# A change to a kernel

A Trainium2 kernel in raw Bass. Each change is traced through the code before it is run; then its result is given, and at the end why.

## The inputs

From the reference program:

~~~python
D_MODEL = 1024
BATCH = 1
SEQ = 256
DEPTH = 2
N_MIXERS = 2
N_EVEN = (DEPTH + 1) // 2
N_ODD = DEPTH // 2
ALPHA = (2.0 * DEPTH) ** 0.25
BETA_INIT = (8.0 * DEPTH) ** -0.25
LN_EPS = 1e-5
GDN_K_HEADS = 4
GDN_V_HEADS = 8
GDN_HEAD_K = 128
GDN_HEAD_V = 128
GDN_KDIM = GDN_K_HEADS * GDN_HEAD_K
GDN_VDIM = GDN_V_HEADS * GDN_HEAD_V
GDN_CONV = 4
GDN_CHUNK = 64
GDN_QKV = 2 * GDN_KDIM + GDN_VDIM
GDN_IN = GDN_QKV + GDN_VDIM + 2 * GDN_V_HEADS
GDN_EPS = 1e-6
SWA_Q_HEADS = 16
SWA_KV_HEADS = 2
SWA_GROUP = SWA_Q_HEADS // SWA_KV_HEADS
SWA_HEAD_DIM = 64
SWA_WINDOW = 128
SWA_BLOCK = 128
SWA_QDIM = SWA_Q_HEADS * SWA_HEAD_DIM
SWA_KVDIM = SWA_KV_HEADS * SWA_HEAD_DIM
SWA_IN = SWA_QDIM + 2 * SWA_KVDIM
REL_BUCKETS = 32
REL_MAX_DIST = 128
FFN_DIM = 2816
N_EXPERTS = 8
TOP_K = 2
EXPERT_DIM = 3584
N_HEADS = 8
HEAD_DIM = 128
ATTN_WIDTH = N_HEADS * HEAD_DIM
IDX_HEADS = 16
IDX_DIM = 64
TOPK_MAX = 256
Q_BLOCK = 128
D_RNN = 1408
RNN_BLOCKS = 16
CONV_WIDTH = 4
LRU_C = 8.0
def setup_inputs(seed=0):
    out = dict(first_inputs(seed))
    for name, value in second_inputs(seed + 1).items():
        if name != "x":
            out[name + "_2"] = value
    return out
def setup_inputs(seed=0):
    import zlib
    import numpy as np
    out = dict(_drawn_inputs(seed))
    spreads = {}
    factors = {'a_norm_w': 4.74,
     'b_b_in': 3.161,
     'b_sinks': 3.87,
     'norm_g_2': 3.681,
     'conv_b_2': 3.017,
     'b_rg_2': 8.0,
     'b_ig_2': 8.0,
     'final_g_2': 2.776}
    for name, (base, spread) in spreads.items():
        noise = np.random.default_rng([zlib.crc32(name.encode()), seed]).standard_normal(out[name].shape)
        drawn = base * np.exp(spread * noise) if base else spread * noise
        out[name] = __import__('jax').numpy.asarray(drawn.astype(out[name].dtype))
    for name, factor in factors.items():
        out[name] = (out[name] * factor).astype(out[name].dtype)
    return out
~~~

## The kernel

This version passes the check below. Parts that the changes do not touch are left out, as marked.

~~~python
from contextlib import ExitStack
import concourse.bass as bass
from concourse import mybir
from concourse.alu_op_type import AluOpType as ALU
F32 = mybir.dt.float32
F32R = mybir.dt.float32r
I32 = mybir.dt.int32
U32 = mybir.dt.uint32
ACT = mybir.ActivationFunctionType
ALL = slice(None)
AX_X = mybir.AxisListType.X
T = 256
D = 1024
# ... lines 14 to 18 left out
PIECES = 5
MORE_PIECES = 9
# ... lines 21 to 25 left out
C_ID, C_ONE, C_ROTA, C_ROTI, C_TRIL, C_LT, C_IOTA = range(7)
# ... lines 27 to 32 left out
SHARED = {
    "pe_start": ("par", "band"),
    "pe_norms": ("g_sums", "sums"),
    "pe_turned": ("k_turned", "v_turned"),
    "pe_decay": ("kk", "kq", "g_rows", "g_split", "kx"),
    "pe_inverse": ("inv_t", "inv_a", "inv", "inv_y", "inv_c", "w"),
# ... lines 39 to 45 stand in the diff
    "pe_o_expert": ("o_gathered", "o_p_picked", "o_h_turned", "o_y_half", "o_spread"),
    "act_hi": ("hi_x", "hi_merge", "ga_hi", "hr_hi"),
    "act_gates": ("b_exp", "rk", "g_exp", "a_exp", "ln", "kds", "egc", "fac", "lam_exp", "sin", "cos", "top2_exp"),
# ... lines 49 to 58 left out
    "act_expert": ("hi_g", "pt", "sg", "hi_h", "y_hi"),
    "act_o_expert": ("o_hi_g", "o_pt", "o_sg", "o_hi_h", "o_y_hi"),
    "dve_lo": ("lo_x", "lo_merge", "ga_lo", "hr_lo"),
# ... lines 62 to 64 left out
    "dve_inverse": ("tm", "upd", "tt"),
    "dve_chunks": ("o_z", "o_ss", "o_gated", "v_rows", "s_rows"),
# ... lines 67 to 73 stand in the diff
    "pool_attention": ("sink",),
    "pool_rnn": ("rnn_tap", "rnn_part", "rnn_xc"),
# ... lines 76 to 82 stand in the diff
class Signals:
    def __init__(self, nc, ctx):
        self.nc, self.ctx, self.sems, self.count, self.value, self.dry = nc, ctx, {}, {}, {}, True
    def sem(self, name):
        name = FAMILY.get(name, name)
# ... lines 88 to 90 left out
    def up(self, name, *key, by=1):
        family = FAMILY.get(name, name)
        n = self.count[family] = self.count.get(family, 0) + by
        self.value[name, key] = n
        return self.sem(name), by
# ... lines 96 to 99 left out
    def at(self, name, *key):
        if self.dry:
            return self.sem(name), 1
        return self.sem(name), self.value[name, key] if key or name != "dve" else self.count[name]
# ... lines 104 to 140 left out
        self.chunks, self.pieces, self.order, self.limit = [], [], [], limit
# ... lines 142 to 160 left out
        self.after = {None: []}
# ... lines 162 to 193 left out
def v3(ap, a):
    return ap.rearrange("p (a b) -> p a b", a=a)
def v4(ap, a, b):
    return ap.rearrange("p (a b c) -> p a b c", a=a, b=b)
def sl(pair, *idx):
    return tuple(x[idx] for x in pair)
# ... lines 200 to 208 left out
def _program(nc, ctx, p, out):
    S = Signals(nc, ctx)
    up, at = S.up, S.at
# ... lines 212 to 214 left out
    parts_ = sbuf("parts", [128, PIECES, 2, 1024], F32R)
    cols_ = sbuf("cols", [128, 2, 8 * T], F32R)
# ... lines 217 to 220 left out
    bank = [ctx.enter_context(nc.psum_tensor(f"bank{i}", [128, 512], F32)) for i in range(8)]
# ... lines 222 to 224 left out
        at = 0
    def take(n):
        a = Stack.at
        Stack.at += n
        assert Stack.at <= WORK, Stack.at
        return work[:, a:a + n]
    consts = take(7 * 128)
    X = v3(take(2 * D), 2)
    XT_both = v3(cols_[:, :, :].rearrange("p a b -> p (a b)"), 8)
# ... lines 234 to 237 left out
    LT = take(24)
    eps = {"ln": LT[:, 16:17], "h": LT[:, 17:18]}
    base = Stack.at
    def C(k):
        return consts[:, k * 128:(k + 1) * 128]
    ident, ones = C(C_ID), C(C_ONE)
# ... lines 244 to 253 left out
    Stack.at = base
# ... lines 255 to 288 left out
    N1.S, N1.KR = heads(X[:, 0, :]), heads(X[:, 1, :])
    N1.OT = XT
    N1.NW = heads(N1.qk.rearrange("p a b -> p (a b)")[:, 0:1024])
    N1.gb, N1.P = v3(tt_flat, 2), v3(kq_flat, 2)
# ... lines 293 to 307 left out
    Stack.at = base
    N2.gb = v3(take(2 * D), 2)
    N2.sg, N2.up = v3(take(2 * T), 2), v3(take(2 * T), 2)
    N2.P, N2.junk = v3(take(2 * D), 2), take(D)
# ... lines 312 to 316 left out
    Stack.at = base
    N3.qT = v3(take(8 * T), 8)
    N3.kd = v3(take(2 * T), 2)
    N3.vv = v3(take(2 * 128), 2)
    N3.st = take(64)
    N3.buf = [take(516) for _ in range(4)]
    N3.pT = v3(take(2 * 512), 2)
    take(8 * T)
    N3.P = v3(take(2 * D), 2)
    junk_at = Stack.at
    N3.junk = take(D)
    N3.gb = v3(take(2 * D), 2)
    assert Stack.at <= WORK - FAST + 4608
    N3.pc = CWB[:, 64:74]
    class B2:
        pass
    Stack.at = base
# ... lines 334 to 336 left out
    B2.flags = take(8)
    B2.fits = B2.flags[:, 1:2].bitcast(I32)
# ... lines 339 to 355 stand in the diff
    N4.hT = [tuple(v3(fast[:, 2560 + 1024 * a + 512 * q:3072 + 1024 * a + 512 * q], 4) for q in range(2)) for a in range(2)]
    rt = N3.junk[:, 0:224]
    B2.tmp = take(4 * T + 4 + 176 + 64)
    N4.lg, N4.sel, _, N4.rank, N4.rank2 = (v3(rt[:, 16 * i:16 * i + 16], 2) for i in range(5))
# ... lines 360 to 365 stand in the diff
    N4.cm = rt[:, 184:185]
    more = [fast[:, 4608 + 2048 * i:6656 + 2048 * i] for i in range(MORE_PIECES - PIECES)]
# ... lines 368 to 370 left out
    Stack.at = B2.base
# ... lines 372 to 377 left out
    Stack.at = max(Stack.at, WORK - FAST)
# ... lines 379 to 392 left out
    L2.rt = v3(take(2 * 512), 2)
# ... lines 394 to 399 left out
    class HN:
        P = v3(sg_hh, 2)
# ... lines 402 to 406 left out
    W = Weights(PIECES)
    def half(q):
# ... lines 409 to 488 left out
    T_bout = out_table(p["b_w_out"][0])
    T_rt = narrow_table(rows_of(p["moe_router"][0], 0, 8), 8)
# ... lines 491 to 495 left out
        src = p["moe_w_down"][0, e][512 * g:512 * g + 512, :]
# ... lines 497 to 547 left out
    def lo_name(x):
        return "pool_lo" if x in POOL_LO else "lo"
    TAILS = [T_aout[5:], T_dn[-1], T_bout[3:]]
    LATE_LO = [[y for x in tail for y in W.after.get(x, ())] for tail in TAILS]
    late = {y for ys in LATE_LO for y in ys}
    H_NEXT = [W.after["bar"], [y for x in T_l[0]["o"][3:] for y in W.after.get(x, ())]]
    late.update(H_NEXT[1])
    TILES = [(0, 1), (0, 1), (1, 0)]
# ... lines 556 to 569 stand in the diff
            if c >= RAW:
                for x in W_.chunks[c - RAW]["pieces"][-2:]:
                    sp.wait_ge(*at(lo_name(x) if o == MAIN else o + "lo", x))
# ... lines 573 to 576 left out
        def load_first():
            for event, (cut, src) in zip(("raw_half", "raw0"), W.chunks[0]["loads"]):
                sp.dma_start(cut(raw_view(W, 0)), src).then_inc(*up(event, 0, by=16))
        sp.dma_start(ident, p["c_main"][:, 0:128]).then_inc(*up("const", by=16))
# ... lines 581 to 591 left out
        sp.wait_ge(*at("flag"))
# ... lines 593 to 596 left out
        before = dict(S.count)
# ... lines 598 to 600 left out
        with sp.Else():
            sp.wait_ge(*at("sum", NE - 1, 1, 1))
# ... lines 603 to 612 left out
        for t in range(2):
            for h, name in enumerate(("final", "final_a")):
                cs = slice(512 * h, 512 * h + 512)
                sp.wait_ge(*at(name, t))
                sp.dma_start(rows_out[:, t, cs], X[:, t, cs]).then_inc(*up("stored", t, h, by=16))
        sp.wait_ge(*at("stored", 1, 1))
    def pool_program(gp):
        def ln_rows(gb, i, j, name):
            gp.dma_start(gb[:, 0, :], bcast(p["ln_g"][i, j], 128)).then_inc(*up("ln_rows", name, by=16))
            gp.dma_start(gb[:, 1, :], bcast(p["ln_b"][i, j], 128)).then_inc(*up("ln_rows", name, by=16))
        bi = p["b_b_in"][0]
        for i, value in ((16, LN_EPS), (17, EPS)):
            gp.memset(LT[:, i:i + 1], value).then_inc(*up("eps"))
        gp.wait_ge(*at("lo_x", "x", 1, 1))
        for dst, src in ((N1.ab[:, 0:8], bcast(p["a_a_log"][0], 128)), (N1.ab[:, 8:16], bcast(p["a_dt_bias"][0], 128))):
            gp.dma_start(dst, src).then_inc(*up("gdn_in", 0, by=16))
        for dst, src in ((oh_b[0:32, :], p["c_oh"]), (em[0:16, :], p["c_em"]), (rb[0:32, :], p["rel_bias"]),
                         (vb, bcast(bi[1152:1280], 128)), (sk, bcast(p["b_sinks"][0], 128))):
# ... lines 631 to 687 left out
        for i, rows in enumerate(band_rows):
# ... lines 689 to 705 left out
        for dst, src in ((z[:, 0:T].bitcast(I32), bcast(p["positions_2"][0], 128)), (cr, p["c_rope"]),
                         (pr[:, 0:88], p["conv_w_2"].rearrange("l j (n c) -> (l j n) c", c=88)),
                         (pr[0:32, 88:176], p["conv_b_2"].rearrange("l (n c) -> (l n) c", c=88)),
                         (pr[32:64, 88:176], p["b_rg_2"].rearrange("l (n c) -> (l n) c", c=88)),
                         (pr[64:96, 88:176], p["b_ig_2"].rearrange("l (n c) -> (l n) c", c=88)),
                         (pr[96:128, 88:176], p["lru_lambda_2"].rearrange("l (n c) -> (l n) c", c=88))):
# ... lines 712 to 795 left out
    def tensor_program(pe):
        lane = Lane()
        tick = lane.tick
        busy = {}
        def claim(b):
            if b in busy:
                for event in busy[b] if isinstance(busy[b], list) else [busy[b]]:
                    pe.wait_ge(*at(*event))
# ... lines 804 to 891 left out
        def narrow(o, x, n, b, tiles=(0, 1), ready=None, ends=True):
            _, w = piece_view(W, x)
            pe.wait_ge(*at(lo_name(x), x))
            claim(b)
            i = W.pieces[x]["slot"]
            both = (parts_[:, i] if i < PIECES else v3(more[i - PIECES], 2))[:, :, 0:8 * n].rearrange("p q (k c) -> p q k c", k=8)
            for t in tiles:
                if ready:
                    pe.wait_ge(*at("lo_x", ready, t, 1))
                o2 = o[:, 2 * n * t:2 * n * t + 2 * n].rearrange("p (q c) -> p q c", q=2)
                for k in range(8):
                    xs = sl(XT, ALL, k, slice(t * 128, (t + 1) * 128))
                    pe.matmul(o2, xs[0], both[:, :, k, :], start=k == 0, stop=False, skip_group_check=True)
                    k_ = pe.matmul(o2[:, 0, :], xs[1], w[0][:, k], start=False, stop=k == 7, skip_group_check=True)
            if ends:
                k_.then_inc(*up("used", x))
# ... lines 908 to 947 left out
        def keep_busy(n, b, x):
            for _ in range(n):
                pe.matmul(bank[b][:, 0:128], x, x, start=True, stop=True)
# ... lines 951 to 1154 left out
        busy[CONV_BANK[4]] = ("taps", 3, 4)
        pe.wait_ge(*at("par_in", 0))
        tr(bank[5][:, 128:202], pr2[0:74, :]).then_inc(*up("par"))
        busy[5] = ("par_rows",)
# ... lines 1159 to 1162 left out
        busy[4] = ("ba",)
# ... lines 1164 to 1168 left out
        busy[5] = ("band_em",)
# ... lines 1170 to 1291 left out
        def norm_cols(n, P, gb):
# ... lines 1293 to 1296 left out
            for t in TILES[n]:
                for g in range(2):
                    b = 6 + g - 2 * t
                    claim(b)
                    for j in range(4):
                        cs = slice((4 * g + j) * 128, (4 * g + j + 1) * 128)
# ... lines 1303 to 1305 left out
                for g in range(2):
                    b = 6 + g - 2 * t
                    for j in range(4):
                        o, cs = bank[b][:, j * 128:(j + 1) * 128], slice((4 * g + j) * 128, (4 * g + j + 1) * 128)
# ... lines 1310 to 1433 left out
        busy[4] = ("swa_k",)
        narrow(bank[5], T_sv, 128, 5)
        busy[5] = ("swa_v",)
# ... lines 1437 to 1452 left out
        def swa_steps():
# ... lines 1454 to 1456 left out
            for i, _ in enumerate(steps):
                if 8 <= i < 8 + WINDOW_PIECES:
                    k = i - 8
                    pe.wait_ge(*at(lo_name(T_bout[k]), T_bout[k]))
# ... lines 1461 to 1477 left out
        for k, t in ((0, 0), (1, 0), (2, 0), (7, 1), (3, 0), (4, 0), (5, 0), (6, 0), (7, 0)):
            if k == 7 and t:
                pe.wait_ge(*at(lo_name(T_bout[7]), T_bout[7]))
                pe.wait_ge(*at("o_cols", "w", 7))
                swa_out(7, 1).then_inc(*up("half", T_bout[7]))
            else:
# ... lines 1484 to 1506 stand in the diff
                for j in range(4):
                    kk = 4 * hf + j
                    if e and o == MAIN:
                        k = tr(bank[b][:, j * 128:(j + 1) * 128], N4.rows[:, kk * 128:(kk + 1) * 128])
                        continue
                    for t in range(2):
                        k = pe.matmul(bank[b][:, j * 128:(j + 1) * 128], X[:, t, kk * 128:(kk + 1) * 128], N4.P_[:, a, t, :], start=t == 0, stop=t == 1)
                k.then_inc(*up(o + "gathered", e, hf))
                busy[b] = (o + "lo_g", e, hf)
            def picked(e):
                a = e % 2
                pe.wait_ge(*at(o + "picks", e))
# ... lines 1519 to 1526 left out
            def gate_up(n, q):
                e, g = STEPS[n]
                a, bb = e % 2, 2 * (n % 2)
                for i, x in enumerate(gu[n][4 * q:4 * q + 4]):
                    _, w = piece_view(W_, x)
                    if g == 0 and q == 0 and i % 2 == 0:
                        pe.wait_ge(*at(o + "lo_g", e, i // 2))
                    pe.wait_ge(*at(o + "lo", x))
                    if i == 0:
                        claim(bb + q)
                    for j in range(2):
                        kk = 2 * i + j
# ... lines 1539 to 1541 left out
            def turn(n):
                pe.wait_ge(*at(o + "hh", n))
# ... lines 1544 to 1548 left out
            def down(n):
                e, g = STEPS[n]
                pe.wait_ge(*at(o + "lo_h", n))
                if n == NS - 1:
                    for h in range(2):
                        for j, x in enumerate(dn[n]):
                            _, w = piece_view(W_, x)
                            if h == 0:
                                pe.wait_ge(*at(o + "lo", x))
# ... lines 1558 to 1564 left out
                for j, x in enumerate(dn[n]):
                    _, w = piece_view(W_, x)
                    pe.wait_ge(*at(o + "lo", x))
# ... lines 1568 to 1586 left out
            def scatter_last(e):
                pe.wait_ge(*at(o + "pt", e))
                for h in range(2):
                    pe.wait_ge(*at(o + "y", e, h))
                    for t in range(2):
# ... lines 1592 to 1596 left out
                        busy[b] = (o + "sum", e, t, h)
            gather(0, 0)
            gather(0, 1)
            for n in range(NS + 3):
                e, g = STEPS[n] if n < NS else (NE, n - NS)
# ... lines 1602 to 1608 stand in the diff
                    picked(0)
                if n == NS + 2:
                    scatter_last(NE - 1)
                elif g == 2 and n > 2 and o == MORE:
# ... lines 1613 to 1615 left out
                if ahead and g in (4, 5):
                    gather(e + 1, g - 4)
# ... lines 1618 to 1627 left out
        def setup_steps():
# ... lines 1629 to 1635 left out
            k.then_inc(*up("two_turned"))
# ... lines 1637 to 1644 left out
        def h_cols(l, t):
            pe.wait_ge(*at("h_rows", l, t))
            pe.wait_ge(*at("h_diag", l, t))
            for g in range(2):
                b = h_bank(t, g)
                claim(b)
                for j in range(4):
                    cs = slice((4 * g + j) * 128, (4 * g + j + 1) * 128)
# ... lines 1653 to 1787 left out
        before = dict(S.count)
# ... lines 1789 to 1826 left out
    def scalar_program(a):
# ... lines 1828 to 1837 left out
        def after(x, W_=W, o=MAIN):
# ... lines 1839 to 1884 left out
        def residual_norm(n, junk, tail):
            for i, t in enumerate(TILES[n]):
                q = LT[:, 8 * t:8 * t + 8]
                a.wait_ge(*at("ln_mean", n, t))
                a.activation(junk, X[:, t, :], ACT.Square, bias=q[:, 2:3], accum_out=q[:, 3:4]).then_inc(*up("ln_sq", n, t))
                a.wait_ge(*at("ln_sq", n, t))
                a.activation(q[:, 4:5], q[:, 3:4], ACT.Sqrt, bias=eps["ln"], scale=1.0 / D).then_inc(*up("ln_sd", n, t))
                if i == 0:
                    for x in tail[:-1]:
                        after(x)
            last = list(W.after.get(tail[-1], ()))
            for i, t in enumerate(TILES[n]):
                for g in range(2):
                    a.wait_ge(*at("cols", n, t, g))
                    a.copy(XT[0][:, 4 * g:4 * g + 4, t * 128:(t + 1) * 128], v3(bank[6 + g - 2 * t][:, :], 4)).then_inc(*up("hi_x", n, t, g))
                for y in ((), last)[i] if n == 2 else (last[:1], last[1:])[i]:
                    hi(W, MAIN, y)
        bi = p["b_b_in"][0]
        for dst, src in ((pr2[0:64, :], p["a_conv_w"][0].rearrange("j (i c) -> (j i) c", c=128)),
                         (pr2[64:72, :], bi[0:1024].rearrange("(a b) -> a b", b=128)),
                         (pr2[72:73, 0:64], bi[1024:1088].unsqueeze(0)), (pr2[72:73, 64:128], bi[1024:1088].unsqueeze(0)),
                         (pr2[73:74, 0:64], bi[1088:1152].unsqueeze(0)), (pr2[73:74, 64:128], bi[1088:1152].unsqueeze(0))):
# ... lines 1907 to 2123 left out
        def attend(units, n0, st, pT, bt, d=0, bo=None):
# ... lines 2125 to 2135 left out
            def turn(i):
# ... lines 2137 to 2140 left out
                a.copy(pT[:, i % 2, :], bank[b][:, :]).then_inc(*up("pT", n0, i))
# ... lines 2142 to 2150 left out
            for i in range(n + 3 + d):
# ... lines 2152 to 2158 left out
                if bo and i % 2 and i >= 5:
                    for u in (i - 5, i - 4):
# ... lines 2161 to 2164 left out
                        a.copy(hi_, src).then_inc(*up("hi_o", u))
# ... lines 2166 to 2183 left out
        after(T_rt)
        a.wait_ge(*at("top2"))
        a.activation(N4.g01[:, :, 1:2], N4.g01[:, :, 1:2], ACT.Exp).then_inc(*up("top2_exp"))
        def experts(o, W_, gu, dn, side):
            def gather(e, hf):
                s = e % 2
                a.wait_ge(*at(o + "gathered", e, hf))
                if hf == 0:
                    if e > 1:
# ... lines 2193 to 2199 stand in the diff
                    a.wait_ge(*at(o + "spread", e - 2, 1, 1))
                    a.wait_ge(*at(o + "y", e - 2, 1))
                elif e > 1:
                    a.wait_ge(*at("y_hi", e - 2, 1))
                if o == MORE or e == NE - 1:
                    a.copy(N4.PT[:, e % 2, :, :], v3(bank[7][:, 0:256], 2))
                a.copy(N4.gs[:, e % 2:e % 2 + 1], bank[7][:, 256:257]).then_inc(*up(o + "pt", e))
            def silu(n):
                bb = 2 * (n % 2)
                a.wait_ge(*at(o + "used", gu[n][3]))
                if n > 1:
                    a.wait_ge(*at(o + "hh", n - 2))
                a.activation(N4.sg[:, n % 2, :], bank[bb][:, :], ACT.Silu).then_inc(*up(o + "sg", n))
            def turn(n):
                a.wait_ge(*at(o + "h_turned", n))
                if n > 1:
# ... lines 2216 to 2221 stand in the diff
                for x in dn[n]:
                    after(x, W_, o)
                if g == 6:
# ... lines 2225 to 2227 left out
                    if o == MAIN and e < NE - 1:
# ... lines 2229 to 2241 left out
            gather(0, 0)
            gather(0, 1)
            fits = None
            for n in range(NS + 1):
                e, g = STEPS[n] if n < NS else (NE, n - NS)
                ahead = n < NS and e + 1 < NE
                if side and n == 8:
                    a.wait_ge(*at("flag"))
                    fits = a.value_load(B2.fits[0:1, :])
# ... lines 2251 to 2257 stand in the diff
                if ahead and g == 3:
                    picked(e + 1)
                if ahead and g in (4, 5):
                    gather(e + 1, g - 4)
# ... lines 2262 to 2264 left out
                if side and n > 2:
# ... lines 2266 to 2290 left out
        def h_deviation(l, t):
            q = LT[:, 8 * t:8 * t + 8]
            a.wait_ge(*at("rows", 3, t) if l == 0 else at("resid", l - 1, t, 1))
# ... lines 2294 to 2297 left out
            a.activation(q[:, 7:8], q[:, 6:7], ACT.Sqrt, bias=eps["h"], scale=1.0 / D).then_inc(*up("h_sd", l, t))
        def h_norm(l):
# ... lines 2300 to 2304 left out
            def ln_deviation(t):
                q = LT[:, 8 * t:8 * t + 8]
                a.wait_ge(*at("ln_mean", 3, t))
                a.activation(HN.junk, N4.fa[:, t, :], ACT.Square, bias=q[:, 2:3], accum_out=q[:, 3:4]).then_inc(*up("ln_sq", 3, t))
                a.wait_ge(*at("ln_sq", 3, t))
                a.activation(q[:, 4:5], q[:, 3:4], ACT.Sqrt, bias=eps["ln"], scale=1.0 / D).then_inc(*up("ln_sd", 3, t))
            if l == 0:
                ln_deviation(0)
            def h_hi(t, g):
                a.wait_ge(*at("cols", ("h", l), t, g))
                a.copy(XT[0][:, 4 * g:4 * g + 4, t * 128:(t + 1) * 128], v3(bank[h_bank(t, g)][:, :], 4)).then_inc(*up("hi_x", ("h", l), t, g))
# ... lines 2316 to 2489 left out
        before = dict(S.count)
# ... lines 2491 to 2529 left out
    def vector_program(v):
        lane = Lane()
        tick = lane.tick
        def lo(W_, o, x):
            src, dst = piece_view(W_, x)
            v.wait_ge(*at(o + "hi", x))
            v.tensor_tensor(dst[1], src, dst[0].bitcast(F32), ALU.subtract).then_inc(*up(o + "lo", x))
        def after(x, W_=W, o=MAIN):
# ... lines 2538 to 2558 left out
        def rm_tiles(blocks, evac, behind=None):
            for c, mine in enumerate(blocks):
                for q, x in enumerate(mine):
                    if evac and x == mine[-1]:
                        for t in range(2):
                            v.wait_ge(*at(("half", "used")[t], x))
# ... lines 2565 to 2580 left out
        def cols_lo(n, dst, t, g, b=None):
            b = 6 + g if b is None else b
            v.wait_ge(*at("hi_x", n, t, g))
            v.tensor_tensor(dst[1][:, 4 * g:4 * g + 4, t * 128:(t + 1) * 128], v3(bank[b][:, :], 4),
                            dst[0][:, 4 * g:4 * g + 4, t * 128:(t + 1) * 128].bitcast(F32), ALU.subtract).then_inc(*up("lo_x", n, t, g))
        def norm_rows(n, gb, P):
            for t in TILES[n]:
                v.wait_ge(*at("ln_p", n, t))
                for cs in (slice(0, 512), slice(512, 1024)):
                    k = v.scalar_tensor_tensor(X[:, t, cs], P[:, t, cs], LT[:, 8 * t + 5:8 * t + 6], gb[:, 1, cs], ALU.mult, ALU.add)
                k.then_inc(*up("rows", n, t))
        def residual_norm(n, gb, P, ends, x_in=None, between=0):
            rest = list(LATE_LO[n])
            if n == 0:
                rest.sort(key=lambda y: y != T_gu[0][0] and y != T_gu[0][1])
            halves_ = [slice(512 * h, 512 * h + 512) for h in range(2)]
            for i, t in enumerate(TILES[n]):
                q = LT[:, 8 * t:8 * t + 8]
                if x_in and i == 0:
                    v.wait_ge(*x_in)
                for h, cs in enumerate(halves_):
                    v.wait_ge(*(at("first", n) if (i, h) == (1, 0) else ends[i]))
                    v.scalar_tensor_tensor(X[:, t, cs], X[:, t, cs], ALPHA, bank[2 * t + h][:, :], ALU.mult, ALU.add, accum_out=q[:, h:h + 1]).then_inc(*up("add", n, t, h))
                v.wait_ge(*at("add", n, t, 1))
                v.tensor_scalar(q[:, 2:3], q[:, 0:1], q[:, 1:2], -1.0 / D, ALU.add, ALU.mult).then_inc(*up("ln_mean", n, t))
                v.wait_ge(*at("ln_mean", n, t))
                if i == 0:
                    v.wait_ge(*at("ln_rows", n))
                for h, cs in enumerate(halves_):
                    k = v.scalar_tensor_tensor(P[:, t, cs], X[:, t, cs], q[:, 2:3], gb[:, 0, cs], ALU.add, ALU.mult)
                k.then_inc(*up("ln_p", n, t))
                v.wait_ge(*at("ln_sd", n, t))
                v.reciprocal(q[:, 5:6], q[:, 4:5]).then_inc(*up("dve"))
                v.wait_ge(*at("dve"))
                v.tensor_scalar(LD[:, t, :], ident, q[:, 5:6], None, ALU.mult).then_inc(*up("ln_diag", n, t))
                if i == 0:
                    for y in rest[:between]:
                        lo(W, MAIN, y)
            del rest[:between]
# ... lines 2620 to 2629 stand in the diff
            v.wait_ge(*at("dve"))
            v.tensor_scalar(d, u, 1.0, 1e-30, ALU.subtract, ALU.add).then_inc(*up("log_d", key))
# ... lines 2632 to 2662 left out
        def gate_inputs():
# ... lines 2664 to 2671 left out
            v.tensor_tensor(t1, bav[:, :, 8:16], N1.ab[:, 8:16].unsqueeze(1).broadcast_to([128, 2, 8]), ALU.add).then_inc(*up("dve"))
# ... lines 2673 to 2680 left out
        def first_part():
            def diff(gi):
# ... lines 2683 to 2685 left out
                for c in range(2):
                    rs = chunk_rows(c)
                    v.tensor_tensor(e[rs, 1], v3(bank[3 + hg][:, :], 4)[rs, :, 64 * c:64 * c + 64], gc[rs, t, 4 * hg:4 * hg + 4].unsqueeze(2).broadcast_to([64, 4, 64]), ALU.subtract).then_inc(*up("g_diff", gi))
# ... lines 2689 to 2692 left out
            def lower(gi):
# ... lines 2694 to 2701 left out
                kk = v3(bank[6][:, 256 * t + 128 * hg:256 * t + 128 * hg + 128], 2).unsqueeze(2).broadcast_to([128, 2, 2, 64])
# ... lines 2703 to 2886 left out
        def attend(units, n0, st, bq, bo, mask, evac, scale, ready=None, d=0):
# ... lines 2888 to 2917 left out
            for i in range(n + 3 + d):
# ... lines 2919 to 2928 left out
                if n0 == "w":
                    if i % 2 and i >= 5:
                        for u in (i - 5, i - 4):
                            src, hi_, lo_ = swa_out_cols(units[u], bo[u % len(bo)])
                            v.wait_ge(*at("hi_o", u))
                            v.tensor_tensor(lo_, src, hi_.bitcast(F32), ALU.subtract).then_inc(*up("o_cols", n0, u))
# ... lines 2935 to 2940 left out
        v.wait_ge(*at("rows", 1, 1))
# ... lines 2942 to 2951 left out
        v.tensor_tensor(N3.vv, vv2[:, :, 0, :], vb.unsqueeze(1).broadcast_to([128, 2, 128]), ALU.add).then_inc(*up("dve"))
        v.wait_ge(*at("dve"))
        v.tensor_tensor(N3.vv, N3.vv, vv2[:, :, 1, :], ALU.add).then_inc(*up("swa_v"))
# ... lines 2955 to 2959 left out
        def swa_mask(u):
            hs, wd, (n, par) = u
            hv = slice(hs[0], hs[-1] + 1, 2)
            return bias[:, hv, 128:256] if n == 0 else bias[:, hv, :]
        def swa_steps():
            yield
            yield
            yield from attend(SWA_UNITS, "w", N3.st, (0, 1), (6, 7), swa_mask, None, 0.125, at("bias", 0), 1)
        g = swa_steps()
        lane.back.append(g)
# ... lines 2970 to 2987 stand in the diff
        v.wait_ge(*at("dve"))
        v.tensor_copy(m1[:, :, 0:1], mx[:, :, 0:1]).then_inc(*up("dve"))
# ... lines 2990 to 2993 left out
        for j, found in ((1, mx), (0, m1)):
            for t in range(2):
                v.match_replace(left[:, j, t, :], found[:, t, :], lg[:, t, :], -3.0e38).then_inc(*up("dve"))
            v.wait_ge(*at("dve"))
            if j:
                v.tensor_scalar(sel, left[:, 1], -2.0e38, None, ALU.is_lt).then_inc(*up("sel"))
        v.tensor_scalar(oh[:, 0], left[:, 0], -2.0e38, None, ALU.is_lt).then_inc(*up("dve"))
        v.tensor_tensor(g01[:, :, 1:2], g01[:, :, 1:2], g01[:, :, 0:1], ALU.subtract).then_inc(*up("top2"))
# ... lines 3002 to 3009 stand in the diff
        def route_ends():
            v.wait_ge(*at("top2_exp"))
            v.tensor_scalar(g01[:, :, 0:1], g01[:, :, 1:2], 1.0, None, ALU.add).then_inc(*up("dve"))
            v.wait_ge(*at("dve"))
            v.reciprocal(g01[:, :, 0:1], g01[:, :, 0:1]).then_inc(*up("dve"))
            v.wait_ge(*at("dve"))
            v.tensor_tensor(g01[:, :, 1:2], g01[:, :, 1:2], g01[:, :, 0:1], ALU.mult).then_inc(*up("dve"))
            v.wait_ge(*at("dve"))
            for t in range(2):
                v.tensor_scalar(gate[:, t, :], oh[:, 0, t, :], g01[:, t, 0:1], None, ALU.mult).then_inc(*up("dve"))
                v.wait_ge(*at("dve"))
                v.scalar_tensor_tensor(gate[:, t, :], oh[:, 1, t, :], g01[:, t, 1:2], gate[:, t, :], ALU.mult, ALU.add).then_inc(*up("chosen"))
            v.wait_ge(*at("ranked"))
            v.tensor_reduce(cm, cnt, AX_X, ALU.max).then_inc(*up("dve"))
            v.wait_ge(*at("dve"))
            v.tensor_scalar(cm, cm, 128.0, None, ALU.is_le).then_inc(*up("dve"))
            v.wait_ge(*at("dve"))
            v.tensor_copy(B2.fits, cm).then_inc(*up("flag"))
            v.tensor_reduce(N4.gt[:, 0, 8:9], C(C_TRIL), AX_X, ALU.add).then_inc(*up("dve"))
            v.wait_ge(*at("dve"))
            v.tensor_scalar(N4.gt[:, 1, 8:9], N4.gt[:, 0, 8:9], 128.0, None, ALU.add).then_inc(*up("dve"))
            v.tensor_scalar(N4.row, N4.gt[:, 0, 8:9], 256.0, None, ALU.add).then_inc(*up("tokens"))
            v.tensor_scalar(rank2, rank, -128.0, None, ALU.add).then_inc(*up("dve"))
            v.wait_ge(*at("dve"))
        def add_last(o, e, t, h):
            f = N4.fa[:, t, 512 * h:512 * h + 512]
            v.wait_ge(*at(o + "spread", e, t, h))
            v.wait_ge(*at(o + "sum", e - 1, t, h))
            v.scalar_tensor_tensor(f, f, 1.0, bank[(6, 0)[t] + h][:, :], ALU.mult, ALU.add, accum_out=LT[:, 8 * t + h:8 * t + h + 1]).then_inc(*up(o + "sum", e, t, h))
        def experts(o, W_, gu, dn, rk, side):
            def picks(e):
# ... lines 3041 to 3046 stand in the diff
            def ids(e):
                f, i = N4.id_f[:, e % 2:e % 2 + 1], bank[7][:, 257:258]
                v.wait_ge(*at("pt", e))
                v.tensor_scalar(f, i, 0.0, N4.row, ALU.is_equal, ALU.mult).then_inc(*up("dve"))
# ... lines 3051 to 3054 left out
                    v.wait_ge(*at("y_out", e - 2))
                v.tensor_copy(N4.ids[:, e % 2:e % 2 + 1], f).then_inc(*up("ids", e))
# ... lines 3057 to 3063 stand in the diff
                v.wait_ge(*at(o + "used", gu[n][7]))
                if n > 1:
                    v.wait_ge(*at(o + "h_turned", n - 2))
                v.tensor_tensor(N4.hh[:, n % 2, :], N4.sg[:, n % 2, :], bank[bb + 1][:, :], ALU.mult).then_inc(*up(o + "hh", n))
            def turn(n):
                v.wait_ge(*at(o + "hi_h", n))
                v.tensor_tensor(N4.hT[n % 2][1], v3(bank[6][:, :], 4), N4.hT[n % 2][0].bitcast(F32), ALU.subtract).then_inc(*up(o + "lo_h", n))
            def down(n, between=None):
# ... lines 3072 to 3074 left out
                if g == 6 and (o == MORE or e == NE - 1):
                    for h in range(2):
                        v.wait_ge(*at(o + "y_hi", e, h))
                        y = N4.y[:, :, 512 * h:512 * h + 512]
                        v.scalar_tensor_tensor(y[:, 1, :], bank[4 + h][:, :], N4.gs[:, e % 2:e % 2 + 1], y[:, 0, :].bitcast(F32), ALU.mult, ALU.subtract).then_inc(*up(o + "y", e, h))
# ... lines 3080 to 3086 left out
            def scatter(e, t):
                for h in range(2):
                    f = N4.fa[:, t, 512 * h:512 * h + 512]
                    v.wait_ge(*at(o + "spread", e, t, h))
                    if e:
                        v.wait_ge(*at(o + "sum", e - 1, t, h))
                    v.tensor_tensor(f, f, bank[6 + h][:, :], ALU.add).then_inc(*up(o + "sum", e, t, h))
            def residual(t):
                v.wait_ge(*at("fa_in"))
# ... lines 3096 to 3111 stand in the diff
                ahead = n < NS and e + 1 < NE
                if side and n == 8:
                    v.wait_ge(*at("flag"))
# ... lines 3115 to 3118 left out
                if g == 2 and n > 2 and o == MORE:
                    scatter(e - 1, 0)
                if side and e == NE - 1 and g in (4, 5):
# ... lines 3122 to 3134 stand in the diff
                if n:
                    turn(n - 1)
                if n > 1:
                    down(n - 2)
                if g == 2 and 2 < n < NS and o == MORE:
                    scatter(e - 1, 1)
                if ahead and g == 2:
                    picks(e + 1)
# ... lines 3143 to 3146 left out
        def setup_steps():
# ... lines 3148 to 3152 left out
            v.wait_ge(*at("two_turned"))
# ... lines 3154 to 3171 left out
            for i in range(2):
# ... lines 3173 to 3178 left out
                v.tensor_scalar(kr, kr, magic, None, ALU.subtract).then_inc(*up("dve"))
# ... lines 3180 to 3229 left out
            v.scalar_tensor_tensor(X[:, t, :], HN.P[:, t, :], q[:, 5:6], N4.gb[:, 1, :], ALU.mult, ALU.add).then_inc(*up("rows", 3, t))
        def ends(l):
# ... lines 3232 to 3234 left out
            for t in range(2):
# ... lines 3236 to 3238 left out
                if l == t == 1:
                    for h, event in enumerate(("quarter", "used")):
                        cs = slice(512 * h, 512 * h + 512)
# ... lines 3242 to 3260 left out
        def layers():
# ... lines 3262 to 3278 left out
            for l in range(2):
# ... lines 3280 to 3444 left out
                def merge(c, t, l=l):
                    cs = slice(512 * c, 512 * c + 512)
# ... lines 3447 to 3470 left out
        before = dict(S.count)
# ... lines 3472 to 3500 left out
    S.dry, S.count = False, {}
# ... lines 3502 to 3572 left out
~~~

## The check

Each version is built for the chip and then run in the instruction-level simulator with its race detector on. The run must end, and the outputs must be finite and agree with the reference within bounds. A version can fail by a data race, a semaphore race, a deadlock, NaN or inf, wrong values, a read of memory that it has not written, or a refusal by the build. The simulator fills memory that was never written with NaN and refuses most reads of bytes that still belong to an earlier tile. The race detector takes semaphore waits and drains, with what follows from them, as order. Queue order serves between TensorE's matmuls and transposes, except in the row-tile case below; on another engine it does not order a compute instruction's write after an earlier compute instruction's read, whatever the distance. It also counts as data races, when nothing orders them, two engines on one PSUM bank and 32-partition quadrant, reads included; two matmuls from different row tiles of one tiling mode into one bank and quadrant; and two Pool instructions in which different Q7 cores both read or both write the same 16 partitions, the cores being counted from each operand's start partition. A wait on an engine's compute instruction covers its earlier compute instructions. Most reads of SBUF or PSUM bytes last written under another tensor's name are refused, padding included.

## Change 1, to the kernel above

~~~diff
--- before.py
+++ after.py
@@ -39,7 +39,7 @@
     "pe_chunks": ("v_new", "kv", "out_sum"),
     "pe_attention": ("scores", "p_turned", "pv"),
     "pe_index": ("rot", "iw_turned", "dots"),
-    "pe_route": ("counts", "two_turned"),
+    "pe_route": ("logit_cols", "logits_turned", "counts", "two_turned"),
     "pe_used": ("used", "half", "first"),
     "pe_merge": ("merge_turned",),
     "pe_expert": ("gathered", "p_picked", "h_turned", "y_half", "spread"),
@@ -67,7 +67,7 @@
     "dve_norm": ("add", "ln_mean", "ln_p", "ln_diag", "rows", "h_rows", "h_diag", "resid", "f_over", "final"),
     "dve_ffn": ("h_sum", "h", "h_lo"),
     "dve_attention": ("over_sums", "masked", "nmax", "probs", "o_cols", "swa_k", "swa_v", "swa_q"),
-    "dve_route": ("tokens", "logits", "sel", "top2", "chosen", "ranked", "flag"),
+    "dve_route": ("tokens", "logit_rows", "logits", "sel", "top2", "chosen", "ranked", "flag"),
     "dve_setup": ("two_rows", "lam_min", "angle", "co_angle"),
     "dve_index": ("sin_sign", "rot_sin", "ik_cos", "roped", "weighed", "kept"),
     "pool_gdn": ("level", "k_beta", "q_dec", "k_dec", "z_scaled", "tt_zero", "aq_zero"),
@@ -76,7 +76,7 @@
     "dve_rnn": ("rnn_ix", "rnn_1a", "rnn_u", "scan", "hr_gated"),
     "dve_columns": ("ga", "gr", "ya"),
     "dve_merge": ("yb", "merged"),
-    "dve_expert": ("picks", "lo_g", "hh", "lo_h", "y", "sum", "ids"),
+    "dve_expert": ("spots", "picks", "lo_g", "hh", "lo_h", "y", "sum", "ids"),
     "dve_o_expert": ("o_picks", "o_lo_g", "o_hh", "o_lo_h", "o_y", "o_sum"),
 }
 FAMILY = {event: family for family, events in SHARED.items() for event in events}
@@ -339,17 +339,18 @@
     B2.base = Stack.at
     class N4:
         pass
-    N4.gb = v3(take(2 * D), 2)
-    N4.fa = v3(take(2 * D), 2)
-    N4.xg = [tuple(v3(cols_[:, q, 1024 * a:1024 * a + 1024], 8) for q in range(2)) for a in range(2)]
-    sg_hh = take(4 * 512)
-    N4.sg, N4.hh = v3(sg_hh[:, 0:1024], 2), v3(sg_hh[:, 1024:2048], 2)
     N4.P_ = v4(take(2 * 256), 2, 2)
     N4.gs = take(16)
     N4.gt = v3(take(32), 2)
     N4.row = take(1)
     N4.id_f = take(2)
     N4.ids = take(2).bitcast(U32)
+    N4.gb = v3(take(2 * D), 2)
+    N4.fa = v3(take(2 * D), 2)
+    N4.xg = [tuple(v3(cols_[:, q, 1024 * a:1024 * a + 1024], 8) for q in range(2)) for a in range(2)]
+    sg_hh = take(4 * 512)
+    N4.sg, N4.hh = v3(sg_hh[:, 0:1024], 2), v3(sg_hh[:, 1024:2048], 2)
+    N4.lT = sg_hh[0:16, 0:512]
     N4.rows, N4.ys = N4.fa[:, 0, :], N4.fa[:, 1, :]
     N4.PT = v4(fast[:, 0:512], 2, 2)
     N4.y = v3(fast[:, 512:2560], 2)
@@ -360,6 +361,7 @@
     N4.gate = N4.gt[:, :, 0:8]
     N4.mx, N4.m1 = (v3(rt[:, 16 * i:16 * i + 16], 2) for i in (5, 6))
     N4.left = v4(rt[:, 192:224], 2, 2)
+    N4.fold, N4.sel_sd = rt[0:16, 32:40], v3(rt[:, 40:42], 2)
     N4.g01 = v3(rt[:, 128:132], 2)
     N4.oh = v4(rt[:, 144:176], 2, 2)
     N4.cnt = rt[:, 176:184]
@@ -556,14 +558,23 @@
     def raw_view(W_, c):
         a, b = W_.chunks[c]["shape"]
         return raw[:, c % RAW, 0:a * b].rearrange("p (a b) -> p a b", a=a)
+    def router_slot():
+        i = W.pieces[T_rt]["slot"]
+        return (parts_[:, i, 0, :] if i < PIECES else more[i - PIECES])[:, 0:128]
     def piece_view(W_, x):
         src = W_.pieces[x]["cut"](raw_view(W_, W_.pieces[x]["chunk"]))
         a, b = src.shape[1], src.shape[2]
         i = W_.pieces[x]["slot"]
+        if W_ is W and x == T_rt:
+            return src, tuple(v3(router_slot(), 8)[:, :, 8 * q:8 * q + 8] for q in range(2))
         if i >= PIECES:
             return src, tuple(v3(more[i - PIECES][:, 1024 * q:1024 * q + a * b], a) for q in range(2))
         return src, tuple(v3(parts_[:, i, q, 0:a * b], a) for q in range(2))
     MAIN, MORE = "", "o_"
+    def gather_bank(o, e, hf):
+        if o == MAIN and e == 0:
+            return (4, 6)[hf]
+        return 6 if (e, hf) == (0, 1) else 7
     def sync_program(sp):
         def load(W_, o, c):
             one_ = W_.chunks[c]
@@ -1484,23 +1495,54 @@
                 pe.wait_ge(*at("o_cols", "w", 9 + 2 * (k // 4)))
                 swa_out(k, 0).then_inc(*up("used", T_bout[k]))
         norm_cols(2, N3.P, N3.gb)
-        narrow(bank[5], T_rt, 8, 5, TILES[2], 2)
-        busy[5] = ("logits",)
+        def logits():
+            pe.wait_ge(*at(lo_name(T_rt), T_rt))
+            both = v3(router_slot(), 8)
+            for t, b in zip(TILES[2], (5, 0)):
+                claim(b)
+                pe.wait_ge(*at("lo_x", 2, t, 1))
+                o = bank[b][0:16, 0:T].rearrange("p (q c) -> p q c", q=2)
+                for k in range(8):
+                    k_ = pe.matmul(o, both[:, k, :], v3(XT_both[:, k, :], 2)[:, :, t * 128:(t + 1) * 128], start=k == 0, stop=k == 7, skip_group_check=True)
+                k_.then_inc(*(up("logit_cols", t) if t == TILES[2][0] else up("used", T_rt)))
+                busy[b] = ("logit_rows", t)
+            claim(7)
+            for t in TILES[2]:
+                pe.wait_ge(*at("logit_rows", t))
+                for q in range(2):
+                    k_ = pe.matmul(bank[7][:, 32 + 8 * t:40 + 8 * t], N4.lT[:, t * T + q * 128:t * T + q * 128 + 128], N4.fold, start=q == 0, stop=q == 1)
+            k_.then_inc(*up("logits_turned"))
+        logits()
+        for hf in range(2):
+            b = gather_bank(MAIN, 0, hf)
+            claim(b)
+            for j in range(4):
+                cs = slice((4 * hf + j) * 128, (4 * hf + j + 1) * 128)
+                pe.matmul(bank[b][:, j * 128:(j + 1) * 128], N3.gb[:, 1, cs], ident, start=j == 0, stop=False, is_transpose=True, skip_group_check=True)
+        claim(1)
+        keep_busy(3, 1, ident)
+        sel = N4.sel
         pe.wait_ge(*at("sel"))
-        claim(7)
-        sel = N4.sel
-        pe.matmul(bank[7][:, 0:8], C(C_LT), sel[:, 0, :], start=True, stop=True)
-        pe.matmul(bank[7][:, 8:16], ones, sel[:, 0, :], start=True, stop=False)
-        pe.matmul(bank[7][:, 8:16], C(C_LT), sel[:, 1, :], start=False, stop=True)
-        pe.matmul(bank[7][:, 16:24], ones, sel[:, 0, :], start=True, stop=False)
-        pe.matmul(bank[7][:, 16:24], ones, sel[:, 1, :], start=False, stop=True).then_inc(*up("counts"))
+        pe.matmul(bank[7][:, 0:16], C(C_LT), sel, start=True, stop=False, skip_group_check=True)
+        pe.matmul(bank[7][:, 8:24], ones, sel[:, 0, :].unsqueeze(1).broadcast_to([128, 2, 8]), start=False, stop=False, skip_group_check=True)
+        pe.matmul(bank[7][:, 16:24], ones, sel[:, 1, :], start=False, stop=True, skip_group_check=True).then_inc(*up("counts"))
+        keep_busy(3, 1, ident)
         busy[7] = ("ranked",)
         def experts(o, W_, gu, dn, side):
             def gather(e, hf):
                 a = e % 2
-                if hf == 0 and (e == 0 or o == MORE):
+                b = gather_bank(o, e, hf)
+                if e == 0 and o == MAIN:
+                    pe.wait_ge(*at("spots"))
+                    for j in range(4):
+                        kk = 4 * hf + j
+                        for t in range(2):
+                            k = pe.matmul(bank[b][:, j * 128:(j + 1) * 128], N3.P[:, t, kk * 128:(kk + 1) * 128], N4.P_[:, 1, t, :], start=False, stop=(j, t) == (3, 1), skip_group_check=True)
+                    k.then_inc(*up("gathered", 0, hf))
+                    busy[b] = ("lo_g", 0, hf)
+                    return
+                if hf == 0 and o == MORE:
                     pe.wait_ge(*at(o + "picks", e))
-                b = 6 if (e, hf) == (0, 1) else 7
                 claim(b)
                 if e and o == MAIN:
                     pe.wait_ge(*at("x_rows", e))
@@ -1602,7 +1644,7 @@
                 ahead = n < NS and e + 1 < NE
                 if n < NS:
                     gate_up(n, 0)
-                if n == 0:
+                if n == (1 if o == MAIN else 0):
                     pe.wait_ge(*at("chosen"))
                     if o == MAIN:
                         pe.wait_ge(*at("tokens"))
@@ -2193,7 +2235,7 @@
                         a.wait_ge(*at(o + "used", gu[7 * (e - 2) + 6][-1]))
                     elif o == MAIN:
                         a.wait_ge(*at("used", T_rt))
-                a.copy(N4.xg[s][0][:, 4 * hf:4 * hf + 4, :], v3(bank[6 if (e, hf) == (0, 1) else 7][:, :], 4)).then_inc(*up(o + "hi_g", e, hf))
+                a.copy(N4.xg[s][0][:, 4 * hf:4 * hf + 4, :], v3(bank[gather_bank(o, e, hf)][:, :], 4)).then_inc(*up(o + "hi_g", e, hf))
             def picked(e):
                 a.wait_ge(*at(o + "p_picked", e))
                 if e > 1 and o == MORE:
@@ -2216,6 +2258,8 @@
                     a.wait_ge(*at(o + "used", dn[n - 2][-1]))
                 elif o == MAIN:
                     a.wait_ge(*at("used", T_bout[-1]))
+                    if n == 0:
+                        a.wait_ge(*at("rows", 2, 0))
                 a.copy(N4.hT[n % 2][0], v3(bank[6][:, :], 4)).then_inc(*up(o + "hi_h", n))
             def down(n, between=None):
                 e, g = STEPS[n]
@@ -2251,7 +2295,7 @@
                 if n < NS:
                     for x in gu[n][0:4]:
                         after(x, W_, o)
-                if n == 0:
+                if n == (1 if o == MAIN else 0):
                     picked(0)
                 if n < NS:
                     silu(n)
@@ -2620,10 +2664,11 @@
             for i, t in enumerate(TILES[n]):
                 for g in range(2):
                     cols_lo(n, XT, t, g, 6 + g - 2 * t)
-                for y in (rest[:1], rest[1:])[i]:
+                for y in (rest[:1], () if n == 2 else rest[1:])[i]:
                     lo(W, MAIN, y)
             if n < 2:
                 norm_rows(n, gb, P)
+            return rest[1:]
         def log1p(y, u, d, key, ready):
             v.wait_ge(*ready)
             v.tensor_scalar(u, y, 1.0, None, ALU.add).then_inc(*up("dve"))
@@ -2970,18 +3015,19 @@
         fm(T_sq, swa_q, ticks=2, behind=1)
         lane.finish(g)
         out_proj(T_bout[:3])
-        residual_norm(2, N3.gb, N3.P, (at("half", T_bout[7]), at("used", T_bout[7])), None, 2)
+        rt_next = residual_norm(2, N3.gb, N3.P, (at("half", T_bout[7]), at("used", T_bout[7])), None, 2)
         lg, sel, gate, rank, rank2, mx, m1, left, g01, oh, cnt, cm = (N4.lg, N4.sel, N4.gate, N4.rank, N4.rank2, N4.mx, N4.m1, N4.left, N4.g01, N4.oh, N4.cnt, N4.cm)
         BIG = 3.0e38
-        rt_next = W.after.get(T_rt, ())
+        rt_next += W.after.get(T_rt, ())
         for t in range(2):
             v.wait_ge(*at("ln_sq", 2, t))
         v.memset(m1, BIG).then_inc(*up("dve"))
-        v.wait_ge(*at("used", T_rt))
-        lg2 = v4(bank[5][:, 0:32], 2, 2)
-        v.tensor_copy(lg, lg2[:, :, 0, :]).then_inc(*up("dve"))
-        v.wait_ge(*at("dve"))
-        v.tensor_tensor(lg, lg, lg2[:, :, 1, :], ALU.add).then_inc(*up("logits"))
+        v.tensor_tensor(N4.fold, ident[0:16, 0:8], ident[0:16, 8:16], ALU.add).then_inc(*up("dve"))
+        for t, b in zip(TILES[2], (5, 0)):
+            v.wait_ge(*(at("logit_cols", t) if t == TILES[2][0] else at("used", T_rt)))
+            v.tensor_copy(N4.lT[:, t * T:(t + 1) * T], bank[b][0:16, 0:T]).then_inc(*up("logit_rows", t))
+        v.wait_ge(*at("logits_turned"))
+        v.tensor_copy(lg, v3(bank[7][:, 32:48], 2)).then_inc(*up("logits"))
         v.wait_ge(*at("logits"))
         for t in range(2):
             v.max(mx[:, t, :], lg[:, t, :]).then_inc(*up("dve"))
@@ -3002,8 +3048,12 @@
         v.wait_ge(*at("dve"))
         v.wait_ge(*at("sel"))
         v.tensor_tensor(oh[:, 1], sel, oh[:, 0], ALU.subtract).then_inc(*up("dve"))
-        norm_rows(2, N3.gb, N3.P)
+        v.tensor_tensor(N4.sel_sd, sel[:, :, 0:1], v3(LT[:, 0:16], 2)[:, :, 5:6], ALU.mult).then_inc(*up("dve"))
+        v.wait_ge(*at("dve"))
         v.wait_ge(*at("counts"))
+        for t in range(2):
+            k = v.tensor_scalar(N4.P_[:, 1, t, :], C(C_IOTA), bank[7][:, 8 * t:8 * t + 1], N4.sel_sd[:, t, :], ALU.is_equal, ALU.mult)
+        k.then_inc(*up("spots"))
         v.tensor_copy(rank, v3(bank[7][:, 0:16], 2)).then_inc(*up("dve"))
         v.tensor_copy(cnt, bank[7][:, 16:24]).then_inc(*up("ranked"))
         v.wait_ge(*at("dve"))
@@ -3041,6 +3091,8 @@
                 if e > 1:
                     v.wait_ge(*at(o + "p_picked", e - 2))
                     v.wait_ge(*at(o + "gathered", e - 2, 1))
+                elif e and o == MAIN:
+                    v.wait_ge(*at("gathered", 0, 1))
                 for t in range(2):
                     k = v.tensor_scalar(N4.P_[:, e % 2, t, :], C(C_IOTA), rk[:, t, e:e + 1], sel[:, t, e:e + 1], ALU.is_equal, ALU.mult)
                 k.then_inc(*up(o + "picks", e))
@@ -3057,7 +3109,7 @@
             def gather(e, hf):
                 s = e % 2
                 v.wait_ge(*at(o + "hi_g", e, hf))
-                v.tensor_tensor(N4.xg[s][1][:, 4 * hf:4 * hf + 4, :], v3(bank[6 if (e, hf) == (0, 1) else 7][:, :], 4), N4.xg[s][0][:, 4 * hf:4 * hf + 4, :].bitcast(F32), ALU.subtract).then_inc(*up(o + "lo_g", e, hf))
+                v.tensor_tensor(N4.xg[s][1][:, 4 * hf:4 * hf + 4, :], v3(bank[gather_bank(o, e, hf)][:, :], 4), N4.xg[s][0][:, 4 * hf:4 * hf + 4, :].bitcast(F32), ALU.subtract).then_inc(*up(o + "lo_g", e, hf))
             def product(n):
                 bb = 2 * (n % 2)
                 v.wait_ge(*at(o + "sg", n))
@@ -3096,16 +3148,20 @@
                 for h in range(2):
                     f, x = (y[:, t, 512 * h:512 * h + 512] for y in (N4.fa, X))
                     v.scalar_tensor_tensor(f, x, ALPHA - 1.0, f, ALU.mult, ALU.add).then_inc(*up("sum", NE - 2, t, h))
-            picks(0)
             if side:
-                route_ends()
-                for y in rt_next[:3]:
+                for y in rt_next[:2]:
                     lo(W_, o, y)
+            else:
+                picks(0)
             gather(0, 0)
+            if side:
+                lo(W_, o, rt_next[2])
+            gather(0, 1)
             if side:
                 for y in rt_next[3:]:
                     lo(W_, o, y)
-            gather(0, 1)
+                picks(0)
+                route_ends()
             fits = None
             for n in range(NS + 1):
                 e, g = STEPS[n] if n < NS else (NE, n - NS)
@@ -3122,13 +3178,15 @@
                     residual(g - 4)
                 if ahead and g in (4, 5):
                     gather(e + 1, g - 4)
-                if side and n == 0:
+                if side and n == 1:
                     ids(0)
                 if side and ahead and g == 3:
                     ids(e + 1)
                 if n < NS:
                     for x in gu[n][4:8]:
                         after(x, W_, o)
+                    if side and n == 0:
+                        norm_rows(2, N3.gb, N3.P)
                     product(n)
                 if side and n > 2:
                     tick()
~~~

### Trace

**1. Hunks in order.**
- SHARED adds `logit_cols` and `logits_turned` (PE), `logit_rows` and `spots` (DVE).
- The N4 layout moves `P_`, `gs`, `gt`, `row`, `id_f`, `ids` ahead of `gb`, `fa`, `sg_hh`, and adds `lT` over `sg_hh`. `fold` and `sel_sd` go into rt columns 32:42.
- `router_slot` and `piece_view` interleave the router's hi and lo parts. `gather_bank` gives banks 4 and 6 for expert 0.
- PE: router logits become [16, 256] in banks 5 and 0, then turn into bank 7 columns 32:48. Beta transposes go to banks 4 and 6, `keep_busy` to bank 1, and counts become three matmuls. Expert 0 gathers from `N3.P`.
- PE and ACT move `picked(0)` to n == 1. ACT adds a wait on `rows` 2, 0.
- DVE delays some `lo` work, writes `spots`, waits before `P_[1]` is reused, and moves `route_ends`, `ids(0)` and `norm_rows(2)`.

**2. Space.** Old and new takes are both 2048+2048+2048+1024+16+32+1+2+2 = 7221 words. The total is unchanged, and `B2.tmp` stays at s+7221, with s the offset of `B2.base` from `base`. New places: `P_` s..s+1024, `gb` from s+1077, `fa` from s+3125, `sg_hh` s+5173..s+7221.

**3. Does the moved memory hit live N3 data?** From `base`, qT is 0..2048, buf 2880..4944, pT 4944..5968, an 8T block to 8016, P 8016..10064, junk to 11088, gb to 13136. `P_` falls among attention operands that PE finished reading before the router logits. `lT` is written after `v.wait_ge(*at("logit_cols", t)...)`, again past attention. `sg` ends at s+6197 and reaches `N3.P` only if s > 1819. The takes that set s are partly left out, so that overlap cannot be shown.

**4. Router weights.** `router_slot()` is 128 columns viewed as [128, 8, 16]; the hi part takes 0:8 of each 16 and the lo part 8:16. All writers through `piece_view` get the same views. The matmul has lhsT [128, 16], rhs `v3(XT_both[:, k, :], 2)[:, :, t*128:...]` = [128, 2, 128] and output [16, 2, 128], 256 fp32 columns in one bank. `XT`'s definition is left out; the name and the k-major view fit hi and lo side by side per k.

**5. Logits by hand.** TILES[2] = (1, 0). Tile 1 goes to bank 5 and increments `logit_cols`; tile 0 goes to bank 0 and increments `used`. DVE copies them to lT columns 256:512 and 0:256 in the same order. `fold[r, c]` is 1 at r = c and r = c+8. The turn sums q = 0 and 1 into columns 40:48, then 32:40. The second `start` clears bits, not data, so tile 1's finished values survive. `fold` precedes `logit_rows` on DVE, so PE's wait covers it. Its bytes are old junk, released by the two `ln_sq` waits.

**6. Bank 7 reuse.** Counts use start=True while columns 32:48 still hold logits. DVE's `lg` copy precedes `sel`, and PE waits on `sel`; that orders the bank. The first matmul writes 0:16. The second covers 8:24: bits are set on 8:16, so it adds tile 0's total, and clear on 16:24, so it overwrites. The third adds tile 1 on 16:24. These equal the old rank and count sums. The rhs is [128, 2, 8] against a flat 16-column output; element counts agree. Whether the builder wants equal dimensions is not printed, and the Trainium skill does not say.

**7. Do the beta transposes seed correctly?** For j = 0, start clears the bank; j = 1..3 overwrite clear columns. The Trainium skill's PSUM page says that a 1- or 2-byte transpose never accumulates, and that an fp32 transpose set the bits. Both operands come from fp32 work memory, so later `start=False` matmuls add. No matmul with start touches banks 4 or 6 between; `keep_busy` is on bank 1 after `claim(1)`.

**8. Values for expert 0.** `N3.P` is (x+mean)·gamma, and `P_[1]` is onehot·sel·rstd, from LT column 8t+5. The sum is the normalized row, plus beta already in the bank. Unused slots now hold beta instead of zero. Their gate sum `gs` comes from `P_[0]` with plain `sel` and is zero there, so they add nothing. `spots` takes rank column 8t of bank 7 as a PSUM pointer scalar and `sel_sd` from SBUF, both fp32. `dve` is awaited before `sel_sd` is read, and `counts` before bank 7.

**9. `P_` lifetime.** `picks(0)` writes `P_[0]`. `picks(1)` overwrites `P_[1]`, and `v.wait_ge(*at("gathered", 0, 1))` holds it until both gathers have read it. Without that line there would be a race; with it there is none.

**10. xg over XT.** ACT writes `xg[0]` in `cols_`, which XT shares. It waits on `("used", T_rt)`, now incremented by the last logit matmul of the last tile. DVE's lo half follows `hi_g`. Banks 4 and 6 are recorded as busy with `lo_g`.

**11. Delayed `norm_rows(2)`.** It reads `N3.P` and `gb[1]` and writes X in trip n = 0, before `product(0)`. PE no longer reads X for expert 0. Is hT able to clobber gb first? ACT's `turn(0)` needs `h_turned(0)`, which follows `hh(0)`, issued after `norm_rows`. The explicit wait on `rows` 2, 0 also holds, tile 0 being last in (1, 0). Pool's waits before it reads X or loads over `B2.tmp` are left out.

**12. Does the new order hang?** DVE reaches `spots` needing only PE counts. PE then gathers without `chosen` and needs `lo` of gu[0][0:4] for gate_up. `residual_norm` returns the postponed pieces, and `rt_next[:2]` go before gather(0,0), `rt_next[2]` after it, the rest after gather(0,1), so none is dropped. At n = 1 PE runs gate_up(1, 0), waits on `chosen` (DVE already past `route_ends`), then `picked(0)`; ACT answers with `pt` and DVE's `ids(0)` follows. One doubt stays: ACT's `after(T_rt)` precedes `hi_g(0,0)`, and its raw loads wait on `lo` of chunk c-RAW, while DVE postpones more pieces. RAW and the chunk sizes are left out, so no cycle is shown.

**13. Semaphore families.** `logit_cols` and `logits_turned` rise only on PE, `logit_rows` and `spots` only on DVE, in program order. Targets are recorded by the dry pass, so reordering shifts both sides together.

**14. Weighing.** No printed line gives a certain fault. Remaining risks are the raw-slot cycle, an unseen Pool wait, and the flat-against-3D matmul shape. The riskiest new access is reading `N3.P` and `gb[1]` after expert work has begun; for hT over `gb[1]` it is closed by the `rows` 2, 0 wait, and for `P_[1]` by the `gathered` wait. The forecast is a pass.

Verdict before the run: it passes the check (chance of passing: 71 in 100).

### Result

The version passed the check.

## Why change 1 passed

A near version failed with a data race:

~~~text
PsumBankConflict: PSUM bank conflict (core 0): PE WRITE(bank5) and the earlier DVE READ(bank5) both use PSUM bank 5, partitions 0-31, and nothing orders them: the earlier instruction is DVE instruction #544 and engine PE is only synchronized with DVE instructions through #541.
Prior Instruction I-36535 : DVE TensorCopy wait:S[s_pe_route]>=1 out=[dt.float32@work_set+10063:[[26560, 16], [1, 256]]] in=[dt.float32@bank5_set+256:[[512, 16], [1, 256]]]  update:S[s_dve_route]++1
[cut]
~~~

From that version to this one:

~~~diff
--- before.py
+++ after.py
@@ -1498,13 +1498,13 @@
         def logits():
             pe.wait_ge(*at(lo_name(T_rt), T_rt))
-            claim(5)
             both = v3(router_slot(), 8)
-            for t in TILES[2]:
+            for t, b in zip(TILES[2], (5, 0)):
+                claim(b)
                 pe.wait_ge(*at("lo_x", 2, t, 1))
-                o = bank[5][0:16, t * T:(t + 1) * T].rearrange("p (q c) -> p q c", q=2)
+                o = bank[b][0:16, 0:T].rearrange("p (q c) -> p q c", q=2)
                 for k in range(8):
                     k_ = pe.matmul(o, both[:, k, :], v3(XT_both[:, k, :], 2)[:, :, t * 128:(t + 1) * 128], start=k == 0, stop=k == 7, skip_group_check=True)
                 k_.then_inc(*(up("logit_cols", t) if t == TILES[2][0] else up("used", T_rt)))
-            busy[5] = ("logits",)
+                busy[b] = ("logit_rows", t)
             claim(7)
             for t in TILES[2]:
@@ -3024,7 +3024,7 @@
         v.memset(m1, BIG).then_inc(*up("dve"))
         v.tensor_tensor(N4.fold, ident[0:16, 0:8], ident[0:16, 8:16], ALU.add).then_inc(*up("dve"))
-        for t in TILES[2]:
+        for t, b in zip(TILES[2], (5, 0)):
             v.wait_ge(*(at("logit_cols", t) if t == TILES[2][0] else at("used", T_rt)))
-            v.tensor_copy(N4.lT[:, t * T:(t + 1) * T], bank[5][0:16, t * T:(t + 1) * T]).then_inc(*up("logit_rows", t))
+            v.tensor_copy(N4.lT[:, t * T:(t + 1) * T], bank[b][0:16, 0:T]).then_inc(*up("logit_rows", t))
         v.wait_ge(*at("logits_turned"))
         v.tensor_copy(lg, v3(bank[7][:, 32:48], 2)).then_inc(*up("logits"))
~~~

The easiest break is between the two router-logit groups. For tile 1, DVE starts `v.tensor_copy(N4.lT[...]...)` as soon as `logit_cols` arrives, while PE goes on to tile 0's eight matmuls.

In the near version both tiles used bank 5, tile 0 in columns 0:256 and tile 1 in 256:512. PE claimed the bank once, before the loop. The message's DVE read is tile 1's copy: it waits for `S[s_pe_route]>=1` and reads `bank5_set+256` on 16 partitions. The PE write is not printed, but the code leaves only tile 0's matmuls: they are the only writes of bank 5 that PE issues after tile 1's group and before it waits for `logit_rows`. Disjoint columns do not help. The message states the rule by bank and partitions 0-31, and the Trainium skill's PSUM page states the same bank-and-quadrant collision for trn2.

Here `zip(TILES[2], (5, 0))` gives tile 1 bank 5 and tile 0 bank 0, on both engines. Bank 0 is free of DVE's residual add: `pe.wait_ge(*at("lo_x", 2, t, 1))` names a DVE instruction issued after all adds. `busy[b] = ("logit_rows", t)` guards each bank's next writer.

The kernel before the change also kept both tiles in bank 5, but DVE first waited for `used` of `T_rt`, the last logit matmul.

The trace in hindsight. The forecast was right. Step 5 decided it by following the two banks through both engines, but it never asked what a shared bank would do and did not close bank 0's previous reader, so the real risk was only partly closed.

Step 2 is false: "2048+2048+2048+1024+16+32+1+2+2 = 7221". `N4.P_` takes `2*256` = 512 words, so the sum is 6709. `P_` ends at s+512, `gb` starts at s+565, `fa` at s+2613, `sg_hh` spans s+4661..s+6709, and `B2.tmp` stays at s+6709.

Step 3 is false: "`sg` ends at s+6197" and "s > 1819". The values are s+5685 and s > 2331.

Step 8 has a sign wrong in "(x+mean)·gamma": `q[:, 2:3]` holds the sum times -1/D, so `N3.P` is (x-mean)·gamma.

Step 9 is false where it says "Without that line there would be a race", and step 14 repeats the reliance. Before `picks(1)`, DVE's `gather(0, 1)` waits for `hi_g` 0, 1, and ACT raises that only after its own wait for `gathered` 0, 1. The order already follows from those waits, so the new line is redundant.

Steps 3, 4, 11 and 12 rested partly on left-out lines. The pass settles, for the simulator, the raw-slot cycle, the unseen Pool waits and the flat-against-3D matmul shape.

To carry over. When a consumer's wait is moved from the end of a matmul series to the end of its first group, check that later groups write another PSUM bank or quadrant or first wait for that consumer's read, and that a new bank's last reader is waited for. Disjoint columns of one bank are not enough.
